# A change to a kernel

A Trainium2 kernel in raw Bass. Each change is traced through the code before it is run; then its result is given, and at the end why.

## The inputs

From the reference program:

~~~python
D_MODEL = 1024
BATCH = 1
SEQ = 256
DEPTH = 1
N_MEM = 256
D_MIX = D_MODEL
D_MLSTM = D_MIX // 2
N_MLSTM_HEADS = 4
MLSTM_HEAD_DIM = D_MLSTM // N_MLSTM_HEADS
MLSTM_CHUNK = 128
CONV_WIDTH = 5
D_GMLP = D_MIX - D_MLSTM
N_GMLP_GROUPS = 4
GMLP_GROUP_DIM = D_GMLP // N_GMLP_GROUPS
GMLP_CHUNK = 128
N_GATES = 4 * N_MLSTM_HEADS
PROJ_COLS = 4 * D_MLSTM + N_GATES + 2 * D_GMLP
N_XATTN_HEADS = 4
XATTN_HEAD_DIM = D_MODEL // N_XATTN_HEADS
N_EXPERT_GROUPS = 4
EXPERTS_PER_GROUP = 8
N_EXPERTS = N_EXPERT_GROUPS * EXPERTS_PER_GROUP
TOP_K_IN_GROUP = 2
D_EXPERT = D_MODEL // 2
MOE_BLOCK = 128
RMS_EPS = 1e-6
LN_EPS = 1e-5
NEG_INIT = -1e30
DEPTH_2 = 2
N_BRANCHES = 3
NORM_EPS = 1e-6
D_HYENA = 512
HYENA_EMB_DIM = 33
HYENA_FILTER_ORDER = 64
HYENA_FAST_DECAY_PCT = 0.3
HYENA_SLOW_DECAY_PCT = 1.5
HYENA_DECAY_TARGET = 1e-2
GLA_HEADS = 4
GLA_KEY_DIM = 512
GLA_VALUE_DIM = 512
GLA_HEAD_K = GLA_KEY_DIM // GLA_HEADS
GLA_HEAD_V = GLA_VALUE_DIM // GLA_HEADS
GLA_CHUNK = 64
def setup_inputs(seed=0):
    out = dict(first_inputs(seed))
    for name, value in second_inputs(seed + 1).items():
        if name != "x":
            out[name + "_2"] = value
    return out
def setup_inputs(seed=0):
    import zlib
    import numpy as np
    out = dict(_drawn_inputs(seed))
    spreads = {}
    factors = {'conv_b': 4.993, 'b_rg': 8.0, 'ln_v_b': 5.698}
    for name, (base, spread) in spreads.items():
        noise = np.random.default_rng([zlib.crc32(name.encode()), seed]).standard_normal(out[name].shape)
        drawn = base * np.exp(spread * noise) if base else spread * noise
        out[name] = jnp.asarray(drawn.astype(out[name].dtype))
    for name, factor in factors.items():
        out[name] = (out[name] * factor).astype(out[name].dtype)
    return out
~~~

## The kernel

This version passes the check below. Parts that the changes do not touch are left out, as marked.

~~~python
import concourse.bass as bass
from concourse import mybir
import contextlib
import numpy as np
F32 = mybir.dt.float32
F32R = mybir.dt.float32r
BF16 = mybir.dt.bfloat16
I32 = mybir.dt.int32
ALU = mybir.AluOpType
ACT = mybir.ActivationFunctionType
AX = mybir.AxisListType
T = 256
# ... lines 13 to 16 left out
U_MOE = 33
GROUPS = 16
UNITS_PER_GROUP = 12
U_B2 = U_MOE + GROUPS * UNITS_PER_GROUP
# ... lines 21 to 27 left out
N_UNITS = U_B2 + (2 * L_CHUNKS + 1) // 2
# ... lines 29 to 48 left out
def constants():
    s = np.arange(128)[:, None]
    t = np.arange(128)[None, :]
    c = np.zeros((128, N_CON), np.float32)
    def put(name, a):
        c[:a.shape[0], CON[name]:CON[name] + a.shape[1]] = a
    put("ident", (s == t).astype(np.float32))
    put("ones", np.ones((128, 128), np.float32))
    put("le", (s <= t).astype(np.float32))
    put("ge", (s >= t).astype(np.float32))
    put("lt", (s < t).astype(np.float32))
    put("mf", np.where(s <= t, 0.0, NEG).astype(np.float32))
    put("mb", np.where(s >= t, 0.0, NEG).astype(np.float32))
    oh = np.zeros((4, 4, 128), np.float32)
# ... lines 63 to 65 left out
    put("iota", np.broadcast_to(np.arange(64, dtype=np.float32)[None], (128, 64)))
    le = (s <= t).astype(np.float32)
    cf = np.concatenate([le - le[:, 63:64], le[:, 63:64], 1.0 - le[:, 63:64]], axis=1)
    ge = (s >= t).astype(np.float32)
    cb = np.concatenate([ge - ge[:, 64:65], ge[:, 64:65], 1.0 - ge[:, 64:65]], axis=1)
    put("cf", cf.astype(np.float32))
    put("cb", cb.astype(np.float32))
    m1 = np.ones((128, 128), np.float32)
# ... lines 74 to 76 left out
    put("m2", np.concatenate([(s > t).astype(np.float32)[:64, :64]] * 2, axis=0))
    edge = np.ones((4, 16), np.float32)
# ... lines 79 to 83 left out
    put("lrone", ((s == 16) | (s == 48)).astype(np.float32))
    put("edge", np.broadcast_to(edge.reshape(1, 64), (128, 64)))
    return c
def dft_tables():
    s = np.arange(256, dtype=np.float64)[:, None]
    w = 2.0 * np.pi * (np.arange(256, dtype=np.float64)[None, :] + 0.5) / 512.0
    a = s * w
    out = np.zeros((128, 4, 2, 256), np.float32)
    out[:, 0] = np.cos(a).reshape(2, 128, 256).transpose(1, 0, 2)
    out[:, 1] = np.sin(a).reshape(2, 128, 256).transpose(1, 0, 2)
    out[:, 2] = (np.cos(a).T / 256.0).reshape(2, 128, 256).transpose(1, 0, 2)
    out[:, 3] = (np.sin(a).T / 256.0).reshape(2, 128, 256).transpose(1, 0, 2)
    return out.reshape(128, 2048)
def filter_tables():
    L = T
    t = np.linspace(0.0, 1.0, L, dtype=np.float32)[:, None]
    w = (2.0 * np.pi * np.arange(L, dtype=np.float32)[:, None] / L).astype(np.float32)
    f = np.linspace(1e-4, 15, 16, dtype=np.float32)[None, :]
    ang = (f * w).astype(np.float32)
    z = np.concatenate([t, np.cos(ang), -np.sin(ang)], axis=-1).astype(np.float32)
    mx, mn = np.log(1e-2) / 0.3, np.log(1e-2) / 1.5
    deltas = np.linspace(mn, mx, 512, dtype=np.float32)
    decay = np.exp(-t * np.abs(deltas)).astype(np.float32)
    return np.ascontiguousarray(z.T), np.ascontiguousarray(decay.reshape(2, 128, 512).transpose(1, 0, 2).reshape(128, 1024))
class Signal:
    def __init__(self, nc, name, step=1):
        self.sem, self.step, self.n, self.at, self.known = nc.alloc_semaphore(name), step, 0, {}, False
    def up(self, *event):
        self.n += self.step
        if event:
            assert self.at.setdefault(event, self.n) == self.n, (self.sem.name, event)
        return self.sem, self.step
# ... lines 116 to 121 left out
class Port:
    def __init__(self, engine=None):
        self.engine, self.met, self.chunk = engine, {}, 0
    def wait_ge(self, sem, value):
        if self.met.get(sem.name, 0) < value:
            self.met[sem.name] = value
            if self.engine:
                self.engine.wait_ge(sem, value)
    def then_inc(self, sem, step):
        return self
    def matmul(self, *a, **k):
        return self.engine.matmul(*a, **k) if self.engine else self
# ... lines 134 to 161 left out
    def dma_start(self, *a):
        return self.engine.dma_start(*a) if self.engine else self
# ... lines 164 to 180 left out
BASE = 16896
R = 7
NH = 6
LAHEAD = 4
CAP = 64
WARM = 12
B2 = 2 * U_B2
MAGIC = 1.5 * 2.0 ** 23
C1, C2 = 6.28125, float(np.float32(2 * np.pi - 6.28125))
C3 = float(np.float32(2 * np.pi - 6.28125 - np.float64(np.float32(C2))))
PI_LO = float(np.nextafter(np.float32(np.pi), np.float32(0)))
SC = 128 ** -0.5
XS = 256 ** -0.5
CON_WIDTH = {"iota": 64, "onehot": 512, "cf": 130, "cb": 130, "m2": 64, "edge": 64, "lrone": 1}
LOW_ON_POOL = {1, 3} | {B2 + l * L_CHUNKS + L_AT[n] + i for l, n, i in
                        ((0, "v", 0), (0, "v", 3), (0, "g", 0), (0, "g", 2),
# ... lines 197 to 205 stand in the diff
    home = {u: u % R for u in range(U_MOE)}
    home.update(FIRST_HOMES)
    follow, u = {}, max(FIRST_HOMES) + 1
    for v in range(U_MOE, U_B2):
        slot = home[v]
        if u < LAST_UNIT.get(slot, N_UNITS):
            home[u] = slot
            follow[v] = u
            u += 1
    assert u == U_B2 + R
    for u in range(u, N_UNITS):
        home[u] = home[u - R]
    return home, follow
class Region:
    def __init__(self, nc, start, end):
        self.nc, self.o, self.end = nc, start, end
    def __call__(self, name, shape, dt=F32, keep=True):
        n = 2 if dt == BF16 else 4
        for w in shape[1:]:
            n *= w
        t = self.nc.alloc_sbuf_tensor_at(name, shape, dt, offset=self.o)
        if keep:
            self.o += (n + 31) // 32 * 32
        assert self.o <= self.end, (name, self.o, self.end)
        return t
class Memory:
    def __init__(self, nc):
        def at(name, shape, off, dt=F32):
            return nc.alloc_sbuf_tensor_at(name, shape, dt, offset=off)
        fix = Region(nc, BASE, 229344)
# ... lines 236 to 238 left out
        LA_AT = fix.o
# ... lines 240 to 253 left out
        self.RING = fix("RING", [128, R, 2048], keep=False)
        self.RINGL = fix("RINGL", [128, R, 2048], F32R)
        Z, ZEND = fix.o, fix.end
        self.P = [nc.alloc_psum_tensor(f"P{i}", [128, 512], F32) for i in range(8)]
        z = Region(nc, Z, ZEND)
        self.KT = z("KT", [128, 8, 256])
        self.MEM = z("MEM", [128, 2, 1024], keep=False)
# ... lines 261 to 272 left out
        self.GV = z("GV", [128, 2, 512], keep=False)
# ... lines 274 to 289 left out
        WF_AT = Z + 34816
        WR_AT = WF_AT + 16384
        assert WR_AT + 8192 <= K1_AT - 8192
        z = Region(nc, Z, K1_AT - 8192)
        XT_AT = z.o
        self.XT = z("XT", [128, 2, 8, 256])
        self.ST = z("ST", [128, 2, 2, 256], F32R)
        GS_AT = z.o
        self.GS = z("GS", [128, 512])
        self.HT = z("HT", [128, 4, 128])
        self.YSH = z("YSH", [128, 1024], F32R)
        self.SS = z("SS", [128, 2, 256], F32R)
        self.SW = z("SW", [128, 2, 256])
        self.RS = z("RS", [128, 7, 64])
        self.MB = z("MB", [128, 2, 32], BF16)
        self.YSL = at("YSL", [128, 1024], CONS_AT + 4 * CON["le"], F32R)
        assert CON["le"] + 1024 <= CON["iota"]
        assert z.o <= WF_AT
# ... lines 308 to 320 stand in the diff
        self.WR = zr("WR", [128, 8, 40])
        self.WRH = zr("WRH", [128, 8, 40], F32R)
        self.WRL = zr("WRL", [128, 8, 40], F32R)
        self.LGT = zr("LGT", [40, 256])
        self.LG = zr("LG", [128, 2, 40])
        self.BRB = zr("BRB", [128, 40])
        self.BRD = zr("BRD", [40, 40])
        self.LTB = zr("LTB", [128, 128], BF16)
        self.ONB = zr("ONB", [128, 128], BF16)
        self.RXH = at("RXH", [128, 4, 256], Z + 16384, F32R)
        self.RXL = at("RXL", [128, 4, 256], Z + 28672, F32R)
        self.RUH = at("RUH", [128, 4, 256], Z, F32R)
        self.RUL = at("RUL", [128, 4, 256], Z + 4096, F32R)
        self.RT = at("RT", [128, 5, 80], Z + 16384)
        self.NHI = at("NHI", [128, 2, 1024], HB_AT, F32R)
        self.NLO = at("NLO", [128, 2, 1024], LB_AT, F32R)
        self.XN2 = at("XN2", [128, 2, 1024], WF_AT + 4096)
        self.H32 = at("H32", [128, 8, 256], XT_AT)
        self.WF = at("WF", [128, 4, 1024], WF_AT + 4096)
        assert WF_AT + 4096 + 16384 <= K1_AT - 8192
        self.GF = at("GF", [128, 2, 512], GS_AT)
        self.HTF = at("HTF", [128, 4, 256], GS_AT + 4096)
# ... lines 343 to 348 stand in the diff
        b2 = Region(nc, Z, K1_AT)
        self.MG = b2("MG", [128, 2, 1024])
        self.GSB = b2("GSB", [128, 2, 512])
        self.X0 = b2("X0", [128, 4, 256])
        self.ZV = b2("ZV", [128, 4, 256])
        self.QPC = b2("QPC", [128, 2, 260])
        self.CVT = b2("CVT", [128, 2, 256])
        QT_AT = b2.o
        self.QT = b2("QT", [128, 4, 256])
        KT_AT = b2.o
        self.KTT = b2("KTT", [128, 4, 256])
        VV_AT = b2.o
        self.VV = b2("VV", [128, 2, 512])
        LAB_AT = b2.o
        self.LAB = b2("LAB", [128, 2, 2, 512])
        QE_AT = b2.o
        self.QE = b2("QE", [128, 2, 2, 130])
        self.KE = b2("KE", [128, 2, 2, 128])
# ... lines 367 to 374 left out
        self.PW = b2("PW", [128, 4, 128], keep=False)
# ... lines 376 to 391 left out
        assert SM_AT + 8192 <= K1_AT
# ... lines 393 to 407 left out
        for name, off in (("ek1", K1_AT), ("ef2", WF_AT + 8192), ("ef1", WF_AT), ("ewr", WR_AT), ("egs", Z + 20480),
                          ("ez", K1_AT - 8192), ("ext", Z + 8192), ("eha", HA_AT), ("ela", LA_AT), ("ew0", WH_AT),
                          ("ew1", WH_AT + 8192), ("ew2", WH_AT + 16384)):
# ... lines 411 to 445 left out
def spread(ap, *shape):
    return ap.unsqueeze(len(ap.shape)).broadcast_to(list(shape))
# ... lines 448 to 450 left out
class Signals:
    def __init__(self, nc):
        self.every = []
        def signal(name, step=1):
            self.every.append(Signal(nc, name, step))
            return self.every[-1]
        self.stream = signal("stream")
        self.unit = signal("unit")
        self.turned = signal("turned")
        self.turn = signal("turn")
        self.product = signal("product")
# ... lines 462 to 477 left out
        self.scale = signal("scale")
        self.norm_lo = signal("norm_lo")
        self.act_lo = signal("act_lo")
        self.drain = signal("drain")
        self.vec = signal("vec")
        self.conv = signal("conv")
        self.count = signal("count")
        self.resid = signal("resid")
        self.merged = signal("merged")
        self.gen_v = signal("gen_v")
        self.lo_p = signal("lo_p")
        self.cleared_p = signal("cleared_p")
        self.gained = signal("gained")
        self.pooled = signal("pooled")
        self.waved = signal("waved")
        self.landed = {name: signal(f"landed_{name}", 16) for name in (*range(R), *EXTRA)}
# ... lines 494 to 502 stand in the diff
        return self.lo_p if c in LOW_ON_POOL else self.lo
    def counted(self):
        for sig in self.every:
            sig.known, sig.total, sig.n = True, sig.n, 0
def fetch(e, m, s, A, u):
    e.dma_start(m.slot[m.home[u]], A["ws"][u]).then_inc(*s.landed[m.home[u]].up(u))
def hi_half(e, m, s, c):
    e.wait_ge(*s.landed[m.home[c // 2]][c // 2])
    if c >= B2 + NH or NH <= c < B2:
        e.wait_ge(*s.stream[c - NH])
    elif c >= B2:
        slot = f"ew{(c - B2) // 2}"
        e.wait_ge(*s.unit[max(u for u in range(U_MOE, U_B2) if m.home[u] == slot)])
    e.activation(m.hi(c), m.raw(c), ACT.Copy).then_inc(*s.hi.up(c))
def hi_halves(e, m, s, first, end):
# ... lines 518 to 526 left out
def square(e, m, s, x, column, scale, *event, width=512):
    n = s.square.n
    e.wait_ge(s.square.sem, n - 1)
    e.activation(m.JNK[:, n % 2 if n > 1 else 0, 0:width], x, ACT.Square, bias=0.0, scale=scale,
# ... lines 531 to 561 left out
def rstd_diagonal(e, m, s, tag, t, before=None):
# ... lines 563 to 883 left out
def scalar_mixer(e, m, s):
# ... lines 885 to 905 left out
    for kind in range(4):
        e.activation((m.IG if kind < 2 else m.FG)[:, kind % 2, :], m.P[m.bank[4]][32 * kind:32 * kind + 4, 0:256],
                     ACT.Identity, bias=m.par("gate_b", p=4, p0=32 * kind), scale=1.0).then_inc(*s.evac.up("gate", kind))
# ... lines 909 to 943 left out
    e.activation(rt, rt, ACT.Ln, bias=1.0).then_inc(*s.func.up("log f"))
# ... lines 945 to 953 left out
    for d in range(2):
        ta, tb = slice(d * 128, d * 128 + 128), slice((1 - d) * 128, (1 - d) * 128 + 128)
        e.activation(m.KWR[:, d, :], m.IG[:, d, ta], ACT.Exp, bias=at_end(m.NC[0:4, :, :], d, d)).then_inc(*s.func.up("kwr", d))
        e.activation(m.SI[:, d, :], m.NC[0:4, d, tb], ACT.Exp, bias=m.SM[0:4, 16 + d:17 + d]).then_inc(*s.func.up("si", d))
# ... lines 958 to 1043 left out
def scalar_conv_in(e, m, s, i):
# ... lines 1045 to 1050 left out
    e.activation(m.QK[:, i, :], bank[:, 0:256], ACT.Identity, bias=m.par("conv_b", i),
# ... lines 1052 to 1340 left out
def sync_attend(e, m, s, A):
# ... lines 1342 to 1345 left out
    e.dma_start(m.WR[:, :, :], A["wr"]).then_inc(*s.wr_in.up(0))
    for u in range(30, U_MOE):
# ... lines 1348 to 1374 left out
def tensor_attend(e, m, s):
# ... lines 1376 to 1380 left out
    b = m.next_bank("bias")
    e.wait_ge(*s.vec["bias diagonal"])
    for sig, event in m.free[b]:
        e.wait_ge(*sig[event])
    e.matmul(m.P[b][:, 0:40], m.con("ones", p=40), m.BRD[:, :], start=True, stop=True).then_inc(*s.product.up("bias"))
    m.free[b] = [(s.drain, ("bias",))]
# ... lines 1387 to 1489 left out
def scalar_att_exp(e, m, s, h):
# ... lines 1491 to 1494 left out
    for t in range(2):
        p = e.activation(m.PX[:, h % 2, t, :], m.P[4 + h % 2][:, t * 256:(t + 1) * 256], ACT.Exp, bias=sm[:, 2 + t:3 + t],
# ... lines 1497 to 1503 left out
def vector_attend(e, m, s):
# ... lines 1505 to 1507 left out
    e.tensor_scalar(m.BRD[:, :], m.con("ident", 0, 40, p=40), m.par("br", p=40), None,
                    ALU.mult).then_inc(*s.vec.up("bias diagonal"))
# ... lines 1510 to 1512 left out
    e.wait_ge(*s.product["bias"])
    e.tensor_copy(m.BRB[:, :], m.P[m.bank["bias"]][:, 0:40]).then_inc(*s.drain.up("bias"))
    lo_halves(e, m, s, 53, 55)
    for h in range(4):
        if h == 3:
            e.wait_ge(*s.wr_in[0])
# ... lines 1519 to 1615 left out
def tensor_route(e, m, s):
    b = m.next_bank("logits")
    assert b != 1
# ... lines 1619 to 1694 left out
def numbered(e, m, s, rest, tag):
    shape = list(rest.shape)
    io = m.con("iota", 0, shape[2]).unsqueeze(1).broadcast_to(shape)
# ... lines 1698 to 1702 left out
def one_hot(e, m, s, rest, index, hot, tag):
    shape = list(rest.shape)
    io = m.con("iota", 0, shape[2]).unsqueeze(1).broadcast_to(shape)
# ... lines 1706 to 1711 left out
def vector_route(e, m, s):
# ... lines 1713 to 1718 left out
    e.wait_ge(*s.drain["bias"])
# ... lines 1720 to 1766 left out
def vector_route_weights(e, m, s):
# ... lines 1768 to 1779 left out
    e.reciprocal(pt, pt).then_inc(*s.vec.up("group weight"))
    e.wait_ge(*s.func["expert exp"])
    e.tensor_scalar(w1, qd, 1.0, None, ALU.add).then_inc(*s.vec.up("w1 under"))
    e.wait_ge(*s.vec["w1 under"])
    e.reciprocal(w1, w1).then_inc(*s.vec.up("w1 over"))
    e.wait_ge(*s.vec["w1 over"])
    e.tensor_tensor(w1, w1, pt, ALU.mult).then_inc(*s.vec.up("w1"))
    e.wait_ge(*s.vec["w1"])
    e.tensor_tensor(w2, w1, qd, ALU.mult).then_inc(*s.vec.up("w2"))
    e.wait_ge(*s.vec["w2"])
    for t in range(2):
        e.tensor_scalar(weights[:, t, :], one[:, t, :], w1[:, t:t + 1], None, ALU.mult).then_inc(*s.vec.up("weight 1", t))
        e.wait_ge(*s.vec["weight 1", t])
        e.scalar_tensor_tensor(weights[:, t, :], two[:, t, :], w2[:, t:t + 1], weights[:, t, :], ALU.mult,
                               ALU.add).then_inc(*s.vec.up("weight", t))
    e.wait_ge(*s.vec["weight", 1])
# ... lines 1796 to 1802 stand in the diff
FILTER_SINE = ((6,), (14,), (), ())
def filter_steps(steps, g):
    n = g - FILTER_FIRST
    return [(n // 4, i) for i in steps[n % 4]] if 0 <= n < 8 else []
def gather_steps(g):
    G = g // 2 + 1
    return [(G, i) for i in ((4, 5) if g % 2 else (2, 3))] if G < GROUPS // 2 else []
def turn_steps(g):
    G = 0 if g == 0 else g // 2 + 1
    return [(G, 7), (G, 8)] if (g == 0 or g % 2) and G < GROUPS // 2 else []
ALL_PARTS = ((0, 0), (0, 1), (1, 0), (1, 1))
def combine_parts(g, late):
    if g == 0 or g == GROUPS - 1:
        return ()
    if g == GROUPS - 2:
        return ALL_PARTS[2:] if late else ALL_PARTS[:2]
    return ALL_PARTS if late else ()
def sync_experts(e, m, s, A):
    e.wait_ge(*s.product["places"])
    e.wait_ge(*s.vec["places"])
    fetch(e, m, s, A, 51)
    for v in range(U_MOE, U_B2):
        if v == first_unit(14):
            watch_count(e, m, s)
        if v == first_unit(15):
            sync_general(e, m, s, A)
# ... lines 1829 to 1852 stand in the diff
        if g == GROUPS - 2:
            watch_count(e, m, s)
        for which in range(2):
            for kp in range(4):
                tensor_products(e, m, s, g, which, kp)
        for G, step in gather_steps(g):
            tensor_prepare(e, m, s, G, step)
        for t, n in combine_parts(g, False):
            tensor_combine_part(e, m, s, g - 1, t, n)
        b = m.next_misc(("hidden", g))
        e.wait_ge(*s.drain["hidden", g])
        for sig, event in m.free[b]:
            e.wait_ge(*sig[event])
        for k in range(4):
            p = e.transpose(m.P[b][:, k * 128:(k + 1) * 128], m.GS[:, k * 128:(k + 1) * 128], m.con("ident"))
        p.then_inc(*s.turn.up("hidden", g))
# ... lines 1869 to 1927 left out
def tensor_products(e, m, s, g, which, kp):
    G, r, u = g // 2, (g // 2) % 2, first_unit(g) + 4 * which + kp
# ... lines 1930 to 1940 left out
    p.then_inc(*s.unit.up(u))
    if kp == 3:
        m.free[which] = [(s.drain, ("hidden", g))] if which else [(s.evac, ("silu", g))]
def tensor_down(e, m, s, g, k):
    u = first_unit(g) + 8 + k
# ... lines 1946 to 1954 left out
    p.then_inc(*s.unit.up(u))
# ... lines 1956 to 1958 left out
    for t in range(2):
        for n in range(2):
            tensor_combine_part(e, m, s, g, t, n)
def tensor_combine_part(e, m, s, g, t, n):
    b = m.next_misc(("combined", g, t, n))
    place = m.ST[:, (g // 2) % 2, g % 2, t * 128:(t + 1) * 128]
    e.wait_ge(*s.drain["places", g // 2, g % 2])
    e.wait_ge(*s.evac["y", g, n])
    for sig, event in m.free[b]:
        e.wait_ge(*sig[event])
    e.matmul(m.P[b][:, :], place, m.YSH[:, n * 512:(n + 1) * 512], start=True, stop=False)
    e.wait_ge(*s.drain["y", g, n])
    e.matmul(m.P[b][:, :], place, m.YSL[:, n * 512:(n + 1) * 512], start=False,
             stop=True).then_inc(*s.combined.up(g, t, n))
    m.free[b] = [(s.drain, ("moe", g, t, n))]
def tensor_filter(e, m, s, l, i):
# ... lines 1975 to 1995 stand in the diff
                 stop=True).then_inc(*s.product.up("taps", l, t, n))
        m.free[b] = [(s.drain, ("taps", l, t, n))]
    if 22 <= i < 26:
# ... lines 1999 to 2005 stand in the diff
            p = e.matmul(m.P[b][:, :], m.TF[:, kind, t, h * 128:(h + 1) * 128], m.HF[:, kind, t, :], start=t == 0,
# ... lines 2007 to 2019 stand in the diff
        e.activation(m.GS[:, :], m.P[0][:, :], ACT.Silu).then_inc(*s.evac.up("silu", g))
        e.wait_ge(*s.turn["hidden", g])
        if g:
            e.wait_ge(*s.unit[first_unit(g) - 1])
        e.activation(m.HT[:, :, :], m.P[m.bank["hidden", g]][:, :].rearrange("p (k s) -> p k s", k=4),
                     ACT.Copy).then_inc(*s.evac.up("hidden", g))
        for G, step in turn_steps(g):
            scalar_prepare(e, m, s, G, step)
        for l, i in filter_steps(FILTER_PRODUCTS, g):
            scalar_filter(e, m, s, l, i)
        e.wait_ge(*s.unit[first_unit(g) + 11])
        if g:
            e.wait_ge(*s.combined[g - 1, 1, 1])
        e.wait_ge(*s.evac["weights", g // 2, g % 2])
        for n in range(2):
            e.activation(m.YSH[:, n * 512:(n + 1) * 512], m.P[2 + n][:, :], ACT.Copy,
                         scale=slot_weight(m, g)).then_inc(*s.evac.up("y", g, n))
        if g == GROUPS - 2:
            scalar_general(e, m, s)
def slot_weight(m, g):
    c = 184 + 2 * ((g // 2) % 2) + g % 2
    return m.SM[:, c:c + 1]
def scalar_prepare(e, m, s, G, step):
    h = step - 7
    e.wait_ge(*s.turn["swt", G, h])
    e.wait_ge(*s.square.now)
    if G:
        e.wait_ge(*s.evac["weights", G - 1, h])
    if G > 1:
        e.wait_ge(*s.drain["y", 2 * G - 4 + h, 1])
    e.activation(m.JNK[:, h, 0:256], m.P[m.bank["swt", G, h]][:, 0:256], ACT.Copy,
                 accum_out=slot_weight(m, 2 * G + h)).then_inc(*s.evac.up("weights", G, h))
def scalar_filter(e, m, s, l, i):
    if i in (6, 14):
        e.wait_ge(*s.vec["sine", l, i - 6])
        e.activation(m.FA[:, :], m.FA[:, :], ACT.Sin).then_inc(*s.func.up("sine", l, i - 6))
# ... lines 2056 to 2062 stand in the diff
    watch_count(e, m, s)
    gpsimd_general(e, m, s)
    e.wait_ge(*s.evac["filter", 0, 1, 1])
    e.wait_ge(*s.combined[GROUPS - 2, 1, 1])
    e.tensor_copy(m.K0[:, :, :, :], m.K0W[:, :, :, :]).then_inc(*s.gained.up("filter"))
def vector_experts(e, m, s):
    vector_prepare(e, m, s, 0, 1)
    vector_norm_rest(e, m, s, 1)
    for k in range(8):
        e.wait_ge(*s.gathered[(0, 3) if k == 7 else ("first", k)])
        e.tensor_scalar(m.XT[:, 0, k, :], first_part(m, k), m.par("g_moe", k), None, ALU.mult).then_inc(*s.drain.up(*first_event(k)))
    most = route_row(m, 6, 1)
    e.tensor_reduce(most, m.P[1][:, 192:224], AX.X, ALU.max).then_inc(*s.count.up("most"))
    e.wait_ge(*s.count["most"])
    e.tensor_copy(m.CNT[:, 0:1], most).then_inc(*s.count.up("ready"))
    vector_route_weights(e, m, s)
    vector_prepare(e, m, s, 0, 6)
    vector_prepare(e, m, s, 1, 1)
    for g in range(GROUPS):
# ... lines 2082 to 2089 left out
        e.wait_ge(*s.unit[first_unit(g) + 7])
# ... lines 2091 to 2101 left out
        e.wait_ge(*s.unit[first_unit(g) + 11])
# ... lines 2103 to 2112 left out
def vector_prepare(e, m, s, G, step):
    pair = slice(4 * G, 4 * G + 4)
    if step == 1:
# ... lines 2116 to 2119 left out
        for t in range(2):
            p = e.tensor_tensor(m.SS[:, t, :].rearrange("p (e c) -> p e c", e=4),
                                m.con("iota").unsqueeze(1).broadcast_to([128, 4, 64]),
                                spread(route_32(m, 1)[:, t, pair], 128, 4, 64), ALU.is_equal)
        p.then_inc(*s.vec.up("slots", G))
    if step in (2, 3, 4, 5):
        q = step - 2
        e.wait_ge(*s.gathered[G, q])
        if G > 1:
            e.wait_ge(*s.unit[first_unit(2 * G - 3) + 7])
        if G % 2:
            e.wait_ge(*s.unit[39])
# ... lines 2132 to 2157 left out
def vector_filter(e, m, s, l, i):
    if 0 <= i < 7 or 8 <= i < 15:
# ... lines 2160 to 2162 left out
        if j == 0:
            e.wait_ge(*s.product["sine", l, first])
            if l:
                e.wait_ge(*s.product["filter", 0, 1, 1])
            e.tensor_scalar(m.FA[:, :], m.P[m.bank["sine", l, first]][0:64, 0:256], hp(2 if first else 0),
                            hp(3 if first else 1), ALU.add, ALU.mult).then_inc(*s.drain.up("sine", l, first))
        if j == 1:
            e.wait_ge(*s.drain["sine", l, first])
            e.tensor_scalar(m.FB[:, :], m.FA[:, :], 1.0 / (2 * np.pi), MAGIC, ALU.mult,
                            ALU.add).then_inc(*s.vec.up("turns", l, first))
        if j == 2:
            e.wait_ge(*s.vec["turns", l, first])
            e.tensor_scalar(m.FB[:, :], m.FB[:, :], -MAGIC, None, ALU.add).then_inc(*s.vec.up("reduce", l, first, 2))
        if 3 <= j < 6:
            e.wait_ge(*s.vec["reduce", l, first, j - 1])
            e.scalar_tensor_tensor(m.FA[:, :], m.FB[:, :], -(C1, C2, C3)[j - 3], m.FA[:, :], ALU.mult,
                                   ALU.add).then_inc(*s.vec.up("reduce", l, first, j))
        if j == 6:
            e.wait_ge(*s.vec["reduce", l, first, 5])
            e.tensor_scalar(m.FA[:, :], m.FA[:, :], PI_LO, -PI_LO, ALU.min, ALU.max).then_inc(*s.vec.up("sine", l, first))
# ... lines 2183 to 2189 stand in the diff
        t = i - 20
# ... lines 2191 to 2197 stand in the diff
            e.wait_ge(*s.vec["even", l, 0])
        e.tensor_tensor(m.XTMP[:, :], m.HF[:, 0, t, :], m.HF[:, 1, t, :], ALU.add)
        e.tensor_tensor(m.HF[:, 1, t, :], m.HF[:, 0, t, :], m.HF[:, 1, t, :], ALU.subtract).then_inc(*s.vec.up("odd", l, t))
        e.wait_ge(*s.vec["odd", l, t])
        e.tensor_copy(m.HF[:, 0, t, :], m.XTMP[:, :]).then_inc(*(s.vec.up("even", l, t)))
def watch_count(e, m, s):
    e.wait_ge(*s.count["ready"])
    e.watch(m.CNT[0:1, 0:1])
def sync_general(e, m, s, A):
    with e.overflow(CAP):
        e.wait_ge(*s.combined[GROUPS - 2, 1, 1])
        e.wait_ge(*s.evac["filter", 1, 1, 1])
        e.wait_ge(*s.gen_a["rows"])
        for ex in range(32):
            u = U_MOE + (ex // 2) * UNITS_PER_GROUP
            parts = A["ws"][u:u + 12].rearrange("k p (e c) -> p k e c", e=2)[:, :, ex % 2, :]
# ... lines 2214 to 2268 left out
def vector_general(e, m, s):
    with e.overflow(CAP):
        e.wait_ge(*s.combined[GROUPS - 2, 1, 1])
        e.wait_ge(*s.evac["filter", 1, 1, 1])
# ... lines 2273 to 2318 left out
def sync_layer(e, m, s, A, l):
    first = lambda name, i=0: chunk_of(l, name, i) // 2
    start = U_B2 if l == 0 else first("v")
    e.wait_ge(*(s.stream[chunk_of(0, "ffn", 61)] if l else s.unit[U_B2 - 1]))
# ... lines 2323 to 2326 left out
    e.dma_start(m.TAB[:, :, :, :], A["dft"]).then_inc(*s.tab_in.up(l))
# ... lines 2328 to 2502 left out
def tensor_decay(e, m, s, l, t):
    for d in range(2):
# ... lines 2505 to 2509 left out
        e.matmul(m.P[b][:, :], m.LRT[32 * d:32 * d + 17, t * 128:(t + 1) * 128], m.W2A[32 * d:32 * d + 17, :], start=True,
                 stop=True).then_inc(*s.product.up("decay", l, t, d))
        m.free[b] = [(s.drain, ("decay", l, t, d))]
def tensor_gla_sums(e, m, s, l, h):
    for d in range(2):
# ... lines 2515 to 2517 left out
        for t in range(2):
            e.wait_ge(*s.vec["log decay", l, t])
# ... lines 2520 to 2661 left out
def scalar_layer(e, m, s, l):
    mix, ffn = f"mix{l}", f"ffn{l}"
    chunk = lambda name, i=0: chunk_of(l, name, i)
    before = (l - 1, 1)
# ... lines 2666 to 2696 left out
    if l == 0:
        e.wait_ge(*s.gained["filter"])
# ... lines 2699 to 2721 left out
    e.activation(m.LRT[:, :], m.P[m.bank[c]][:, 0:256], ACT.Identity, bias=m.con("lrone"),
# ... lines 2723 to 2730 left out
    for t in range(2):
        v = m.LAB[:, t, :, :]
        e.wait_ge(*s.drain["decay", l, t, 1])
        e.activation(v, v, ACT.Exp, scale=-1.0).then_inc(*s.func.up("exp decay", l, t))
        e.wait_ge(*s.func["exp decay", l, t])
        e.activation(v, v, ACT.Ln, bias=1.0).then_inc(*s.func.up("log decay", l, t))
# ... lines 2737 to 2824 left out
    for i in range(22):
# ... lines 2826 to 2839 left out
        e.activation(m.CVT[:, r, :], m.P[m.bank[c]][:, 0:256], ACT.Identity, bias=m.par(f"fcb{l}", i),
# ... lines 2841 to 2890 left out
def scalar_hyena(e, m, s, l, i):
# ... lines 2892 to 2901 left out
    e.activation(hyena_part(m, i), bank[:, 0:256], ACT.Identity, bias=m.par(f"hcb{l}", i),
# ... lines 2903 to 2906 left out
    before = {"pb": None, "gb": "pb", "hb": "gb"}[which]
# ... lines 2908 to 2931 left out
def gpsimd_layer(e, m, s, l):
    low = [c for c in sorted(LOW_ON_POOL) if chunk_of(l, "v") <= c < chunk_of(l, "ffn")]
    tail = [c for c in sorted(LOW_ON_POOL) if c >= chunk_of(1, "v") and c < chunk_of(1, "g")] if l == 0 else []
    e.wait_ge(*(s.stream[chunk_of(0, "ffn", 61)] if l else s.unit[U_B2 - 1]))
# ... lines 2936 to 3012 left out
def vector_layer(e, m, s, l):
# ... lines 3014 to 3058 left out
    for t in range(2):
        e.wait_ge(*s.func["log decay", l, t])
        e.tensor_scalar(m.LAB[:, t, :, :], m.LAB[:, t, :, :], -1.0 / 16.0, -1.0, ALU.mult,
                        ALU.max).then_inc(*s.vec.up("log decay", l, t))
# ... lines 3063 to 3159 left out
def vector_final_norm(e, m, s):
# ... lines 3161 to 3171 left out
    for n in range(2):
        for t in range(2):
            x = m.X[:, t, n * 512:(n + 1) * 512]
            e.wait_ge(*s.g_final_in[0])
# ... lines 3176 to 3182 left out
def vector_decay(e, m, s, l, t):
    for d in range(2):
        e.wait_ge(*s.product["decay", l, t, d])
        e.wait_ge(*s.vec["pooled", l, 3])
        e.tensor_scalar(m.LAB[:, t, d, :], m.P[4 + 2 * t + d][:, :], -20.0, None, ALU.max).then_inc(*s.drain.up("decay", l, t, d))
# ... lines 3188 to 3222 left out
def vector_gla_weights(e, m, s, l, h):
# ... lines 3224 to 3226 left out
    e.tensor_tensor(m.ATT[:, :, :], sv[:, :, 0:128], m.con("m1").unsqueeze(1).broadcast_to([128, 2, 128]), ALU.mult)
    e.tensor_tensor(m.AT2[:, :, :], sv[:, :, 128:192], m.con("m2").unsqueeze(1).broadcast_to([128, 2, 64]),
# ... lines 3229 to 3240 left out
        product = m.P[m.bank[chunks[0], t]][:, :]
# ... lines 3242 to 3253 left out
def vector_spectrum(e, m, s, l, h):
# ... lines 3255 to 3257 left out
    if l == 0:
        e.wait_ge(*s.gained["filter"])
# ... lines 3260 to 3263 left out
    e.tensor_tensor(m.TMP[:, 0, :], zs, KF[:, 1, h, :], ALU.mult).then_inc(*s.vec.up("spectrum", l, h))
    e.tensor_tensor(m.YY[:, 1, h, :], zs, KF[:, 0, h, :], ALU.mult).then_inc(*s.drain.up("spectrum", l, h, 1))
    e.tensor_tensor(m.TMP[:, 1, :], zr, KF[:, 1, h, :], ALU.mult).then_inc(*s.drain.up("spectrum", l, h, 0))
def sync_program(e, m, s, A):
    sync_start(e, m, s, A)
    sync_attend(e, m, s, A)
    sync_experts(e, m, s, A)
    sync_layer(e, m, s, A, 0)
    sync_layer(e, m, s, A, 1)
    sync_end(e, m, s, A)
def tensor_program(e, m, s):
    m.begin()
    tensor_mixer(e, m, s)
    tensor_attend(e, m, s)
    tensor_route(e, m, s)
    tensor_experts(e, m, s)
# ... lines 3280 to 3290 stand in the diff
def vector_program(e, m, s):
    vector_mixer(e, m, s)
    vector_attend(e, m, s)
    vector_route(e, m, s)
    vector_experts(e, m, s)
    vector_between(e, m, s)
    vector_layer(e, m, s, 0)
    vector_layer(e, m, s, 1)
def gpsimd_program(e, m, s):
    gpsimd_start(e, m, s)
    gpsimd_mixer(e, m, s)
    gpsimd_experts(e, m, s)
    gpsimd_between(e, m, s)
    gpsimd_layer(e, m, s, 0)
    gpsimd_layer(e, m, s, 1)
# ... lines 3306 to 3312 stand in the diff
    s.counted()
    with nc.Block() as block:
        @block.sync
        def _(e):
# ... lines 3317 to 3323 stand in the diff
        @block.gpsimd
        def _(e):
            gpsimd_program(Port(e), m, s)
        @block.tensor
        def _(e):
            tensor_program(Port(e), m, s)
    assert all(sig.n == sig.total for sig in s.every)
def host_arrays(I):
    ws = np.zeros((N_UNITS, 128, 2048), np.float32)
    flat = ws.reshape(N_UNITS, 128, 2, 1024)
    def put(c, a):
        flat[c // 2, :, c % 2, :] = a.reshape(128, 1024)
    def kt(w):
        return w.reshape(-1, 128, w.shape[1]).transpose(1, 0, 2)
    def t_cols(c, w, col, n):
        for i in range(n):
# ... lines 3340 to 3344 left out
    w, kvx = I["w_in"][0], I["w_kv_x"][0]
    gates = np.zeros((1024, 128), np.float32)
# ... lines 3347 to 3358 left out
    for h in range(2):
        n_cols(31 + 4 * h, kvx, 1024 + 512 * h)
        n_cols(39 + 4 * h, I["w_out"][0], 512 * h, (2, 3, 0, 1))
        n_cols(57 + 4 * h, I["w_o_x"][0], 512 * h)
    t_cols(47, kvx, 768, 2)
    t_cols(49, I["w_q_x"][0], 0, 8)
    for g in range(GROUPS):
        u = U_MOE + g * UNITS_PER_GROUP
        for m, name in enumerate(("w_gate", "w_up")):
            a = I[name][0][2 * g:2 * g + 2].reshape(2, 4, 2, 128, 512)
            ws[u + 4 * m:u + 4 * m + 4] = a.transpose(1, 3, 0, 2, 4).reshape(4, 128, 2048)
        a = I["w_down"][0][2 * g:2 * g + 2].reshape(2, 4, 128, 1024)
        ws[u + 8:u + 12] = a.transpose(1, 2, 0, 3).reshape(4, 128, 2048)
    for l in range(2):
        c0 = 2 * U_B2 + l * L_CHUNKS
        at = lambda n: c0 + L_AT[n]
        w2 = I["w_in_2"][l]
# ... lines 3376 to 3381 left out
        lr = np.zeros((1024, 128), np.float32)
# ... lines 3383 to 3386 left out
        for b, (n, src) in enumerate((("pb", "pool"), ("gb", "gla"), ("hb", "hyena"))):
            gate0 = 4128 + 1024 * {"hyena": 0, "gla": 1, "pool": 2}[src]
            br = I[f"w_br_{src}_2"][l]
# ... lines 3390 to 3392 left out
        for h in range(2):
            n_cols(at("wo") + 4 * h, I["w_out_2"][l], 512 * h)
        up, dn = I["ffn_w_up_2"][l], kt(I["ffn_w_down_2"][l])
# ... lines 3396 to 3409 left out
    gw2 = np.zeros((2, 49, 512), np.float32)
    for l in range(2):
        for d in range(2):
            gw2[l, 32 * d:32 * d + 16] = I["gla_gate_w2_2"][l, d]
            gw2[l, 32 * d + 16] = I["gla_gate_b_2"][l, d]
    par = np.zeros((128, N_PAR), np.float32)
    def vec(name, v):
        v = v.reshape(-1, 128).T if v.size >= 128 else v.reshape(-1, 1)
        par[:v.shape[0], PAR[name]:PAR[name] + v.shape[1]] = v
    for n in ("g_mix", "g_mem", "g_xattn", "g_moe", "g_head", "conv_w", "conv_b"):
        vec(n, I[n][0])
    for i, kind in enumerate((0, 2, 1, 3)):
        par[32 * i:32 * i + 4, PAR["gate_b"]] = I["gate_b"][0][4 * kind:4 * kind + 4]
    par[0:40, PAR["br"]] = np.concatenate([I["b_rg"][0], np.full(4, NEG, np.float32), I["b_re"][0]])
    vec("gfin", I["g_final"])
    for l in range(2):
        vec(f"mix_pre{l}", I["norm_mix_pre_2"][l])
        vec(f"ffn_pre{l}", I["norm_ffn_pre_2"][l])
        vec(f"hcw{l}", I["hy_conv_w_2"][l])
        vec(f"hcb{l}", I["hy_conv_b_2"][l])
        for i, n in enumerate(("b1", "freq1", "b2", "freq2")):
            par[0:64, PAR[f"hf{l}"] + i] = I[f"hy_filt_{n}_2"][l]
        vec(f"gla_norm{l}", I["gla_norm_2"][l])
# ... lines 3433 to 3438 stand in the diff
        "w_sT": I["w_s"][0].transpose(2, 0, 1),
# ... lines 3440 to 3447 stand in the diff
    import numpy as _np
    import concourse.bacc as _bacc
    from concourse import mybir as _mybir
    from concourse.bass_utils import run_bass_kernel_spmd as _run
    nc = _bacc.Bacc("TRN2", target_bir_lowering=False, num_devices=1)
    arrays, args = {}, {}
    for name, a in host_arrays({k: _np.asarray(v) for k, v in inputs.items()}).items():
        arrays[f"in_{name}_dram"] = a
        args[name] = nc.dram_tensor(f"in_{name}_dram", a.shape, _mybir.dt.from_np(a.dtype), kind="ExternalInput").ap()
    args["out"] = nc.dram_tensor("out_0_dram", (1, 256, 1024), _mybir.dt.float32, kind="ExternalOutput").ap()
    program(nc, args)
    r = _run(nc, [arrays], core_ids=[0])
    return r.results[0]["out_0_dram"]
~~~

## The check

Each version is built for the chip and then run in the instruction-level simulator with its race detector on. The run must end, and the outputs must be finite and agree with the reference within bounds. A version can fail by a data race, a semaphore race, a deadlock, NaN or inf, wrong values, a read of memory that it has not written, or a refusal by the build. The simulator fills memory that was never written with NaN and refuses most reads of bytes that still belong to an earlier tile.

## Change 1, to the kernel above

~~~diff
--- before.py
+++ after.py
@@ -197,9 +197,9 @@
                          (1, "v", 0), (1, "v", 1), (1, "v", 3), (1, "g", 0), (1, "g", 2),
                          (0, "ffn", 12), (1, "ffn", 12))}
 EXTRA = ("ek1", "egs", "ez", "ef2", "ef1", "ext", "eha", "ela", "ew0", "ew1", "ew2", "ewr")
-ONCE = U_MOE + 12
-LAST_UNIT = {"egs": ONCE, "ext": ONCE, "ef1": U_MOE + 28, "ef2": U_MOE + 28, "eha": U_MOE + 28, "ela": U_MOE + 28,
-             "ewr": U_MOE + 28, "ek1": U_MOE + 6 * UNITS_PER_GROUP, "ez": U_B2, "ew0": U_B2, "ew1": U_B2, "ew2": U_B2}
+ONCE, TABLES_FREE, K1_FREE = U_MOE + 12, U_MOE + 5 * UNITS_PER_GROUP, U_MOE + 13 * UNITS_PER_GROUP
+LAST_UNIT = {"egs": ONCE, "ext": ONCE, "ef1": TABLES_FREE, "ef2": TABLES_FREE, "eha": TABLES_FREE, "ela": TABLES_FREE,
+             "ewr": TABLES_FREE, "ek1": K1_FREE, "ez": U_B2, "ew0": U_B2, "ew1": U_B2, "ew2": U_B2}
 FIRST_HOMES = {33: "ek1", 34: "egs", 35: "ez", 36: "ef2", 37: "ef1", 38: 5, 40: 6, 41: "eha", 42: "ela", 43: 0, 39: "ext",
                44: 1, 45: "ew0", 46: 2, 47: 3, 48: 4, 49: "ew1", 50: "ew2", 51: "ewr"}
 def homes():
@@ -308,13 +308,10 @@
         z.o = WF_AT
         self.GF2 = z("GF2", [128, 1024], keep=False)
         self.HF = z("HF", [128, 2, 2, 512])
-        self.HBI = z("HBI", [1, 512])
         self.XTMP = z("XTMP", [128, 512])
-        self.W3 = z("W3", [64, 1024])
-        assert z.o == WR_AT
-        self.ZP = z("ZP", [33, 256])
-        self.W1 = z("W1", [33, 64])
-        self.W2 = z("W2", [64, 64])
+        self.FW = z("FW", [64, 2048])
+        self.W3, self.HBI, self.ZP = self.FW[:, 0:1024], self.FW[0:1, 1024:1536], self.FW[0:33, 1536:1792]
+        self.W1, self.W2 = (self.FW[0:n, c:c + 128].rearrange("p (l n) -> p l n", l=2) for n, c in ((33, 1792), (64, 1920)))
         self.FA = z("FA", [64, 256])
         self.FB = z("FB", [64, 256])
         zr = Region(nc, WR_AT, z.end)
@@ -343,6 +340,7 @@
         self.K0W = at("K0W", [128, 2, 2, 512], HA_AT)
         self.K0 = at("K0", [128, 2, 2, 512], HB_AT)
         z = Region(nc, LA_AT, LA_AT + 8192)
+        self.TABLES = z("TABLES", [128, 2048], keep=False)
         self.TF = z("TF", [128, 2, 2, 256])
         self.DEC = z("DEC", [128, 2, 512])
         self.K1 = at("K1", [128, 2, 2, 512], K1_AT)
@@ -494,9 +492,7 @@
         self.x_in, self.x1_in, self.ident_in, self.par_in = (signal(n, 16) for n in ("x_in", "x1_in", "ident_in", "par_in"))
         self.mem0_in, self.mem1_in, self.con_in = (signal(n, 16) for n in ("mem0_in", "mem1_in", "con_in"))
         self.ln_g_in, self.ln_b_in, self.b_s_in, self.w_s_in = (signal(n, 16) for n in ("ln_g_in", "ln_b_in", "b_s_in", "w_s_in"))
-        self.wr_in, self.dft_in, self.decay_in = (signal(n, 16) for n in ("wr_in", "dft_in", "decay_in"))
-        self.g_final_in, self.zpos_in, self.hbias_in = (signal(n, 16) for n in ("g_final_in", "zpos_in", "hbias_in"))
-        self.hw1_in, self.hw2_in, self.hw3_in = (signal(n, 16) for n in ("hw1_in", "hw2_in", "hw3_in"))
+        self.wr_in, self.tables_in, self.fw_in, self.g_final_in = (signal(n, 16) for n in ("wr_in", "tables_in", "fw_in", "g_final_in"))
         self.gw2_in, self.pool_w_in, self.tab_in = (signal(n, 16) for n in ("gw2_in", "pool_w_in", "tab_in"))
         self.gain_in, self.gen_in, self.out = (signal(n, 16) for n in ("gain_in", "gen_in", "out"))
     def lo_of(self, c):
@@ -1796,7 +1792,7 @@
     e.scalar_tensor_tensor(route_32(m, 2), route_32(m, 1), float(CAP), weights, ALU.is_ge, ALU.mult).then_inc(*s.vec.up("left over"))
 def first_unit(g):
     return U_MOE + g * UNITS_PER_GROUP
-FILTER_FIRST = 4
+FILTER_FIRST = 7
 FILTER_PRODUCTS = ((0,), (8,), (16, 17, 18, 19), (22, 23, 24, 25))
 FILTER_LATE = ((0,), (8,), (16, 17, 18, 19), ())
 FILTER_EARLY = ((1, 2, 3, 4, 5, 6), (9, 10, 11, 12, 13, 14), (20, 21), ())
@@ -1829,24 +1825,7 @@
         if v in m.follow:
             e.wait_ge(*s.unit[v])
             fetch(e, m, s, A, m.follow[v])
-        if v == first_unit(3):
-            sync_tables(e, m, s, A)
-            sync_filter(e, m, s, A, 0)
-        if v == first_unit(8):
-            sync_filter(e, m, s, A, 1)
     e.dma_start(m.GF2[:, :], A["g_final"].partition_broadcast(128)).then_inc(*s.g_final_in.up(0))
-def sync_tables(e, m, s, A):
-    e.wait_ge(*s.unit[60])
-    e.dma_start(m.TF[:, :, :, :], A["dft"][:, 0:1024]).then_inc(*s.dft_in.up(0))
-    e.dma_start(m.DEC[:, :, :], A["decay"]).then_inc(*s.decay_in.up(0))
-    e.dma_start(m.ZP[:, :], A["zpos"]).then_inc(*s.zpos_in.up(0))
-def sync_filter(e, m, s, A, l):
-    if l:
-        e.wait_ge(*s.product["filter", 0, 1, 1])
-    e.dma_start(m.W1[:, :], A["hw1"][l]).then_inc(*s.hw1_in.up(l))
-    e.dma_start(m.W2[:, :], A["hw2"][l]).then_inc(*s.hw2_in.up(l))
-    e.dma_start(m.W3[:, :], A["hw3"][l]).then_inc(*s.hw3_in.up(l))
-    e.dma_start(m.HBI[:, :], A["hbias"][l].unsqueeze(0)).then_inc(*s.hbias_in.up(l))
 def tensor_experts(e, m, s):
     tensor_gather_first(e, m, s)
     for g in range(GROUPS):
@@ -1975,21 +1954,20 @@
     if i in (0, 8):
         b = m.next_misc(("sine", l, i))
         if i == 0:
-            e.wait_ge(*s.hw1_in[l])
-            e.wait_ge(*s.zpos_in[0])
+            e.wait_ge(*s.fw_in[0])
         else:
-            e.wait_ge(*s.hw2_in[l])
+            e.wait_ge(*s.fw_in[0])
             e.wait_ge(*s.func["sine", l, 0])
         for sig, event in m.free[b]:
             e.wait_ge(*sig[event])
         x, w = (m.ZP, m.W1) if i == 0 else (m.FA, m.W2)
-        e.matmul(m.P[b][0:64, 0:256], w[:, :], x[:, :], start=True, stop=True).then_inc(*s.product.up("sine", l, i))
+        e.matmul(m.P[b][0:64, 0:256], w[:, l, :], x[:, :], start=True, stop=True).then_inc(*s.product.up("sine", l, i))
         m.free[b] = [(s.drain, ("sine", l, i))]
     if 16 <= i < 20:
         t, n = (i - 16) // 2, i % 2
         b = m.next_misc(("filter", l, t, n))
         e.wait_ge(*s.func["sine", l, 8])
-        e.wait_ge(*s.hw3_in[l])
+        e.wait_ge(*s.fw_in[l])
         for sig, event in m.free[b]:
             e.wait_ge(*sig[event])
         e.matmul(m.P[b][:, :], m.FA[:, t * 128:(t + 1) * 128], m.W3[:, n * 512:(n + 1) * 512], start=True,
@@ -1999,7 +1977,7 @@
         kind, h = (i - 22) // 2, i % 2
         b = m.next_misc(("spectrum", l, kind, h))
         e.wait_ge(*s.vec["even", l, 1])
-        e.wait_ge(*s.dft_in[0])
+        e.wait_ge(*s.tables_in[0])
         for sig, event in m.free[b]:
             e.wait_ge(*sig[event])
         for t in range(2):
@@ -2007,13 +1985,25 @@
                          stop=t == 1)
         p.then_inc(*s.product.up("filter", l, kind, h))
         m.free[b] = [(s.evac, ("filter", l, kind, h))]
-def scalar_experts(e, m, s):
+def scalar_tables(e, m, s, A):
+    e.wait_ge(*s.unit[TABLES_FREE - 1])
+    e.dma_start(m.TABLES[:, :], A["ftabs"]).then_inc(*s.tables_in.up(0))
+    e.dma_start(m.FW[:, :], A["fw"][0]).then_inc(*s.fw_in.up(0))
+def scalar_filter_weights(e, m, s, A):
+    e.wait_ge(*s.product["filter", 0, 1, 1])
+    e.wait_ge(*s.vec["bias", 0])
+    e.dma_start(m.FW[:, 0:1536], A["fw"][1][:, 0:1536]).then_inc(*s.fw_in.up(1))
+def scalar_experts(e, m, s, A):
     e.preload_act_table_set("silu_and_others")
     for g in range(GROUPS):
         if g == GROUPS - 2:
             watch_count(e, m, s)
         for l, i in filter_steps(FILTER_SINE, g - 1):
             scalar_filter(e, m, s, l, i)
+        if g == FILTER_FIRST - 1:
+            scalar_tables(e, m, s, A)
+        if g == FILTER_FIRST + 4:
+            scalar_filter_weights(e, m, s, A)
         e.wait_ge(*s.unit[first_unit(g) + 3])
         if g:
             e.wait_ge(*s.turn["hidden", g - 1])
@@ -2056,7 +2046,7 @@
     if 22 <= i < 26:
         kind, h = (i - 22) // 2, i % 2
         e.wait_ge(*s.product["filter", l, kind, h])
-        e.wait_ge(*s.unit[first_unit(7)])
+        e.wait_ge(*s.unit[(K1_FREE if l else TABLES_FREE) - 1])
         e.activation((m.K1 if l else m.K0W)[:, kind, h, :], m.P[m.bank["spectrum", l, kind, h]][:, :],
                      ACT.Copy).then_inc(*s.evac.up("filter", l, kind, h))
 def gpsimd_experts(e, m, s):
@@ -2183,7 +2173,7 @@
     if 16 <= i < 20:
         t, n = (i - 16) // 2, i % 2
         e.wait_ge(*s.product["taps", l, t, n])
-        e.wait_ge(*s.decay_in[0])
+        e.wait_ge(*s.tables_in[0])
         e.tensor_tensor(m.HF[:, n, t, :], m.P[m.bank["filter", l, t, n]][:, :], m.DEC[:, t, :],
                         ALU.mult).then_inc(*s.drain.up("taps", l, t, n))
     if i in (20, 21):
@@ -2191,7 +2181,7 @@
         if t == 0:
             e.wait_ge(*s.drain["taps", l, 1, 1])
             e.memset(m.HF[0:1, 1, 0, :], 0.0).then_inc(*s.vec.up("no tap", l))
-            e.wait_ge(*s.hbias_in[l])
+            e.wait_ge(*s.fw_in[l])
             e.tensor_tensor(m.HF[0:1, 0, 0, :], m.HF[0:1, 0, 0, :], m.HBI[:, :], ALU.add).then_inc(*s.vec.up("bias", l))
             e.wait_ge(*s.vec["bias", l])
         else:
@@ -3280,11 +3270,11 @@
     tensor_between(e, m, s)
     tensor_layer(e, m, s, 0)
     tensor_layer(e, m, s, 1)
-def scalar_program(e, m, s):
+def scalar_program(e, m, s, A):
     scalar_mixer(e, m, s)
     scalar_attend(e, m, s)
     scalar_route(e, m, s)
-    scalar_experts(e, m, s)
+    scalar_experts(e, m, s, A)
     scalar_between(e, m, s)
     scalar_layer(e, m, s, 0)
     scalar_layer(e, m, s, 1)
@@ -3306,7 +3296,7 @@
 def program(nc, A):
     m, s = Memory(nc), Signals(nc)
     tensor_program(Port(), m, s)
-    scalar_program(Port(), m, s)
+    scalar_program(Port(), m, s, A)
     vector_program(Port(), m, s)
     gpsimd_program(Port(), m, s)
     sync_program(Port(), m, s, A)
@@ -3317,7 +3307,7 @@
             sync_program(Port(e), m, s, A)
         @block.scalar
         def _(e):
-            scalar_program(Port(e), m, s)
+            scalar_program(Port(e), m, s, A)
         @block.vector
         def _(e):
             vector_program(Port(e), m, s)
@@ -3433,6 +3423,13 @@
         vec(f"pool_s{l}", I["pool_scale_2"][l])
         vec(f"fcw{l}", I["ffn_conv_w_2"][l])
         vec(f"fcb{l}", I["ffn_conv_b_2"][l])
+    dft, (zpos, decay) = dft_tables(), filter_tables()
+    fw = np.zeros((2, 64, 2048), np.float32)
+    fw[:, :, 0:1024], fw[:, 0, 1024:1536] = I["hy_filt_w3_2"], I["hy_bias_2"]
+    fw[:, 0:33, 1536:1792] = zpos
+    for l in range(2):
+        fw[:, 0:33, 1792 + 64 * l:1856 + 64 * l] = I["hy_filt_w1_2"][l]
+        fw[:, :, 1920 + 64 * l:1984 + 64 * l] = I["hy_filt_w2_2"][l]
     out = {
         "x": I["x"][0].reshape(2, 128, 1024), "mem": I["mem"][0].reshape(2, 128, 1024), "ws": ws, "par": par,
         "con": constants(), "ln_g": I["ln_v_g"][0], "ln_b": I["ln_v_b"][0], "b_s": I["b_s"],
@@ -3440,8 +3437,7 @@
         "wr": kt(np.concatenate([I["w_rg"][0], np.zeros((1024, 4), np.float32), I["w_re"][0]], axis=1)),
         "gw2": gw2, "pool_w": I["pool_w_2"].transpose(0, 2, 1, 3), "g_final": I["g_final"],
         "post": np.stack([I["norm_mix_post_2"], I["norm_ffn_post_2"]], axis=1),
-        "dft": dft_tables(), "decay": filter_tables()[1], "zpos": filter_tables()[0],
-        "hw1": I["hy_filt_w1_2"], "hw2": I["hy_filt_w2_2"], "hw3": I["hy_filt_w3_2"], "hbias": I["hy_bias_2"],
+        "dft": dft, "ftabs": np.concatenate([dft[:, 0:1024], decay], axis=1), "fw": fw,
     }
     return {k: np.ascontiguousarray(v) for k, v in out.items()}
 def kernel(**inputs):
~~~

### Trace

1. Hunks in order.
 - Constants: ONCE=45, TABLES_FREE=33+60=93, K1_FREE=33+156=189. Slots ef1, ef2, eha, ela, ewr stay in the weight ring until unit 92 (before: 60), ek1 until 188 (before: 104).
 - Memory: HBI, W3, ZP, W1, W2 become views of one FW [64,2048]; TABLES [128,2048] overlays TF and DEC at LA_AT.
 - Signals: seven DMA semaphores become tables_in and fw_in.
 - FILTER_FIRST 4→7, so the filter runs in groups 7..14 (before: 4..11).
 - sync_tables and sync_filter go; scalar_tables and scalar_filter_weights issue DMAs from the scalar queue at g=6 and g=11.
 - tensor_filter, scalar_filter and vector_filter change waits and W1/W2 indexing.
 - The scalar programs gain `A`; the host packs `fw` and `ftabs`.

2. homes(). FIRST_HOMES puts units 33..51 in 19 slots (7 ring, 12 extra), so u starts at 52. The loop over v=33..224 has 192 trips; the assert needs 232-52=180 assignments, hence 12 refusals. An extra slot is refused once, when its last occupant v meets u≥LAST_UNIT; after that it holds no further v. Ring slots are never refused. All limits are ≤225, so each extra's last occupant is ≤224 and is visited. 192-12=180 holds whatever the limits. egs and ext are refused at once, as 52≥45. The assert passes.

3. Does a weight unit ever land in a slot after its bytes become tables? Slots limited by TABLES_FREE hold only u≤92. `e.wait_ge(*s.unit[TABLES_FREE - 1])` waits for unit 92, the last down unit of group 4. `p.then_inc(*s.unit.up(u))` is on the PE instruction, and the Trainium skill's TensorE page states that matmuls complete in program order, so all PE reads of units ≤92 are over. Their fetches landed before those reads.

4. FW layout in bytes from WF_AT: HF 0..8192, XTMP 8192..10240, FW 10240..18432, FA to 19456, FB to 20480. ef1 is 0..8192, ef2 8192..16384, ewr 16384..24576. The region's limit K1_AT-8192 is at least WR_AT+8192 = WF_AT+24576 by the kept assert, so FB ends inside with 4096 bytes left. None of these buffers lies outside ef1, ef2, ewr.
 HF, XTMP, FA and FB have no wait on unit 92 of their own. The vector's first FA write waits `s.product["sine", l, first]`; that matmul waits `s.fw_in[0]`, whose DMA follows unit 92. HF waits on the taps product, later in the same chain. Closed.

5. TABLES: z spans LA_AT..LA_AT+8192, and 2048 floats are 8192 bytes. With keep=False, TF takes floats 0..1023 and DEC 1024..2047. Host `ftabs` is dft[:, 0:1024], which is kinds 0 and 1 of out[:,4,2,256], then decay 1024. The layouts agree. `s.tables_in[0]`=16 guards both readers.

6. FW contents. W3 at 0:1024; HBI row 0 at 1024:1536; ZP rows 0:33 at 1536:1792; W1 at 1792:1920 as (l n), l=2, n=64; W2 at 1920:2048. Host writes 1792+64l..1856+64l and 1920+64l..1984+64l, ending at 2048. `w[:, l, :]` is [33,64] or [64,64], contiguous, with FA, ZP and weights all from partition 0. The HBI add has both inputs on partition 0. Unused rows are zeros from np.zeros, so every byte of FW is written before use.

7. Does the second load overwrite anything live? `m.FW[:, 0:1536]` touches only W3 and HBI. W3's layer-0 reads precede `s.product["filter", 0, 1, 1]` on PE, which completes in order. HBI's layer-0 read is the add carrying `s.vec.up("bias", 0)`, and the scalar waits for it. ZP, W1, W2 at 1536.. are untouched, so the layer-1 sine matmuls need only the first load. No overlap is left.

8. Semaphore fw_in: 16 from load 0, 32 from load 1. Could a wait for 16 be satisfied by load 1's partial increments? Load 1 is issued after the PE passed 16 (product filter 0) and the vector passed 16 (`fw_in[0]` precedes bias 0). So load 0 has fully landed before load 1 is issued. Layer-1 waits ask for 32. No mixed count. tables_in has a single DMA.

9. Scalar order. At g=6 its wait for unit 92 is already met, since at g=5 it waited for unit first_unit(5)+11=104. At g=11 product filter 0,1,1 was already awaited at g=10 by scalar_filter (n=3), and bias 0 precedes it through "even". Neither new wait blocks. PE first needs fw_in at g=7, and 32 at g=13 (n=6, taps).

10. Trips of filter_steps: g=7 n=0 sine 0; g=8 sine 8; g=9 taps; g=10 spectrum; g=11..14 the same with l=1. Scalar sines run at g-1: layer 1's at g=12 and g=13, the second before the g=13 taps' result is needed. At g=14 products 22..25 are evacuated before `scalar_general`, so `evac["filter",1,1,1]` precedes every general path's wait for it. The vector has empty late and early lists at n=7, but its early steps are called with g-1, so at g=14 it still owes steps 20 and 21 of layer 1, for which PE's spectrum products wait.

11. K1: written at g=14 after unit 188; ek1 holds only u≤188. K0W at HA_AT is written at g=10 after unit 92; eha holds only u≤92. Both close on the changed wait in scalar_filter.

12. GF2, loaded by sync after the v loop, overlays HF[:,0]. Layer-1 filter products now read HF in group 14, much nearer. The loop's last follow waits are for ring units among the final ones: the eleven slots alive at the end hold about the last eleven units, seven of them ring, so a unit ≥213 is awaited. Its matmul comes after group 14's filter matmuls on PE. Ordered.

13. Is the shift from even to odd FILTER_FIRST harmful? Spectrum evacuation moves to even groups, taps to odd groups beside turn_steps. Misc banks come from next_misc, with frees waited on explicitly, so reuse stays guarded; a cyclic wait would need the vector's and PE's relative order in lines 1869-1927 and 2082-2112, which are left out. The printed lines show none: on the scalar, prepare precedes filter, and filter's inputs come from earlier vector work.

14. DMAs from the scalar queue are a legal HWDGE use, with no cast and no transpose. `A` reaches both the counting and the emitting pass.

15. Weighing: no fault found. The riskiest new access is the load of FW[:, 0:1536] over layer 0's W3 and HBI; `e.wait_ge(*s.vec["bias", 0])` with the product wait above it closes it. The remaining doubt is the unseen interleaving of banks in groups 9 to 14. A pass is expected.

Verdict before the run: it passes the check (chance of passing: 84 in 100).

### Result

The version read memory that it had not written, or went out of bounds.

~~~text
RuntimeError: Attempt to read data for sbuf tensor DEC_134 (id: 91) accessed memory that's potentially conflicting with
  - TABLES_132 (line 226, 
~~~

## Trying a fix

The message, which is cut after `line 226, `, says that a read through DEC met bytes that conflict with TABLES. Line 226 is the common allocation line in `Region`. With `keep=False`, `TABLES`, then `TF` and `DEC`, are allocated as three tensors over the same 8192 bytes at LA_AT. `e.dma_start(m.TABLES[:, :], A["ftabs"])` writes these bytes as TABLES. The layer-0 taps product in group 9 then reads `m.DEC[:, t, :]`, so the bytes still belong to TABLES. Step 5 compared only offsets. The added `TABLES` line and its single load set this off. `m.TF` would fail the same way in group 10. A repair must give writer and readers one tensor; views, as FW already has, keep the single load and its semaphore.

~~~diff
--- before.py
+++ after.py
@@ -341,7 +341,7 @@
         self.K0 = at("K0", [128, 2, 2, 512], HB_AT)
         z = Region(nc, LA_AT, LA_AT + 8192)
-        self.TABLES = z("TABLES", [128, 2048], keep=False)
-        self.TF = z("TF", [128, 2, 2, 256])
-        self.DEC = z("DEC", [128, 2, 512])
+        self.TABLES = z("TABLES", [128, 2048])
+        self.TF = self.TABLES[:, 0:1024].rearrange("p (k t n) -> p k t n", k=2, t=2)
+        self.DEC = self.TABLES[:, 1024:2048].rearrange("p (t n) -> p t n", t=2)
         self.K1 = at("K1", [128, 2, 2, 512], K1_AT)
         b2 = Region(nc, Z, K1_AT)
~~~

The load and both readers now name one tensor, and `tables_in` still orders them. TF remains floats 0..1023 and DEC 1024..2047 with the same shapes, and the region still ends at LA_AT + 8192. The W1 and W2 views already use this slicing and rearranging. The remaining risk is what the stop in the taps hid: the spectrum, the second FW load, and the bank order in groups 10 to 14 on left-out lines. Chance of passing: 85 in 100.

The patched version passed the check.

The pass confirms that slicing TF and DEC from TABLES ends the refusal, and that the later groups run; the patched version was not run on a chip. Addresses, instructions and waits stay the same, so the patch quiets a check on ownership and gives up nothing. "Step 5 compared only offsets" is false: it also compared the host layout and named the semaphore. Nor does the taps product on PE read `m.DEC`: the reader is the vector's `e.tensor_tensor` into `m.HF`, which waits for that product.

## Why change 1 failed

The deciding rule is the check's own: most reads of bytes that still belong to an earlier tile are refused, this one too. Before the change `sync_tables` wrote `m.TF` and `m.DEC` under the names that were read.

A chip would likely get the right values (not run). The Trainium skill's SBUF page describes an operand as a start address and step/count pairs, and `s.tables_in[0]` orders the DMA before both readers.

The trace in hindsight. Step 5 went wrong. It noted that "with keep=False, TF takes floats 0..1023 and DEC 1024..2047", compared the host layout, and closed on "`s.tables_in[0]`=16 guards both readers". That settles address and order, but assumes that separate allocations over the same bytes count as one tensor. Nothing asked under which name the bytes were written.

The printed code showed it: `Region.__call__` calls `alloc_sbuf_tensor_at` anew for each name. The same diff builds W3, HBI, ZP, W1 and W2 as slices of `self.FW`, the form that TF and DEC lacked until the patched version. Step 6 passed over the contrast.

Step 15 then ranked the reload of FW as the riskiest access. Step 8's "Layer-1 waits ask for 32" is false of the layer-1 sine matmuls: they ask for `s.fw_in[0]`, which is 16, and need only the first load, as step 7 said. Only the layer-1 taps and the bias add ask for 32. This had no part in the failure. The counts rechecked (180 assignments, units 92 and 188, FB ending at 20480) hold.

To carry over. When bytes come to be written under another name, as when several loads are merged into one DMA, check that each old buffer that is read without a write of its own is a view of the newly written tensor and not a second allocation over the same bytes: equal offsets and a correct semaphore wait do not satisfy a checker that tracks bytes by tensor.
